# A change to a kernel

A Trainium2 kernel in Tile. Each change is traced through the code before it is run; then its result is given, and at the end why.

## The inputs

From the reference program:

~~~python
D_MODEL = 2048
BATCH = 1
SEQ = 256
DEPTH = 2
N_MIXERS = 2
N_MLSTM = (DEPTH + 1) // 2
N_GDN = DEPTH // 2
CHUNK = 64
EPS = 1e-6
ML_H = 4
ML_DV = D_MODEL // ML_H
ML_DQK = ML_DV // 2
GATE_SOFTCAP = 15.0
GK_H = 16
GV_H = 32
GD_K = 128
GD_V = 128
CONV_K = 4
MEM_LEN = 256
XA_H = 4
XA_DH = 128
D_FF = 4 * D_MODEL
ML_SPLITS = np.cumsum([ML_H * ML_DQK, ML_H * ML_DQK, ML_H * ML_DV, ML_H * ML_DV, ML_H]).tolist()
ML_IN = 2 * ML_H * ML_DQK + 2 * ML_H * ML_DV + 2 * ML_H
GDN_QKV = 2 * GK_H * GD_K + GV_H * GD_V
GDN_SPLITS = np.cumsum([GDN_QKV, GV_H * GD_V, GV_H]).tolist()
GDN_IN = GDN_QKV + GV_H * GD_V + 2 * GV_H
kernel_name = "hybrid_mlstm_gdn_memxattn_sandwich"
_drawn_inputs = setup_inputs
def setup_inputs(seed: int = 0) -> dict:
    key = jax.random.key(seed)
    ks = jax.random.split(key, 24)
    f32 = jnp.float32
    def nrm(k, shape, fan_in):
        return jax.random.normal(k, shape, f32) * (fan_in ** -0.5)
    def gain(k, shape):
        return 1.0 + 0.02 * jax.random.normal(k, shape, f32)
    dt = jnp.exp(jax.random.uniform(ks[20], (N_GDN, GV_H), f32) * (math.log(0.1) - math.log(0.001)) + math.log(0.001))
    return {
        "x": jax.random.normal(ks[0], (BATCH, SEQ, D_MODEL), f32),
        "mem": jax.random.normal(ks[1], (BATCH, MEM_LEN, D_MODEL), f32),
        "norm_g": gain(ks[2], (DEPTH, 6, D_MODEL)),
        "mem_norm_g": gain(ks[3], (D_MODEL,)),
        "w_mem_kv": nrm(ks[4], (D_MODEL, 2 * XA_H * XA_DH), D_MODEL),
        "w_xq": nrm(ks[5], (DEPTH, D_MODEL, XA_H * XA_DH), D_MODEL),
        "w_xo": nrm(ks[6], (DEPTH, XA_H * XA_DH, D_MODEL), XA_H * XA_DH),
        "w_up": nrm(ks[7], (DEPTH, D_MODEL, D_FF), D_MODEL),
        "w_down": nrm(ks[8], (DEPTH, D_FF, D_MODEL), D_FF),
        "mlstm_w_in": nrm(ks[9], (N_MLSTM, D_MODEL, ML_IN), D_MODEL),
        "mlstm_b_gates": jnp.concatenate([0.1 * jax.random.normal(ks[10], (N_MLSTM, ML_H), f32),
                                          3.0 + 3.0 * jax.random.uniform(ks[11], (N_MLSTM, ML_H), f32)], axis=-1),
        "mlstm_head_g": gain(ks[12], (N_MLSTM, ML_H * ML_DV)),
        "mlstm_w_out": nrm(ks[13], (N_MLSTM, ML_H * ML_DV, D_MODEL), ML_H * ML_DV),
        "gdn_w_in": nrm(ks[14], (N_GDN, D_MODEL, GDN_IN), D_MODEL),
        "gdn_conv_w": nrm(ks[15], (N_GDN, CONV_K, GDN_QKV), CONV_K),
        "gdn_a_log": jnp.log(jax.random.uniform(ks[16], (N_GDN, GV_H), f32, 1.0, 16.0)),
        "gdn_dt_bias": dt + jnp.log(-jnp.expm1(-dt)),
        "gdn_norm_g": gain(ks[17], (N_GDN, GD_V)),
        "gdn_w_out": nrm(ks[18], (N_GDN, GV_H * GD_V, D_MODEL), GV_H * GD_V),
    }
def setup_inputs(seed=0):
    import zlib
    import numpy as np
    out = dict(_drawn_inputs(seed))
    spreads = {}
    factors = {}
    for name, (base, spread) in spreads.items():
        noise = np.random.default_rng([zlib.crc32(name.encode()), seed]).standard_normal(out[name].shape)
        drawn = base * np.exp(spread * noise) if base else spread * noise
        out[name] = __import__('jax').numpy.asarray(drawn.astype(out[name].dtype))
    for name, factor in factors.items():
        out[name] = (out[name] * factor).astype(out[name].dtype)
    return out
~~~

## The kernel

This version passes the check below. Parts that the changes do not touch are left out, as marked.

~~~python
from contextlib import ExitStack
import concourse.bass as bass
from concourse import mybir
from concourse.masks import make_identity
from concourse._compat import with_exitstack
F32 = mybir.dt.float32
F32R = mybir.dt.float32r
AF = mybir.ActivationFunctionType
ALU = mybir.AluOpType
AX = mybir.AxisListType
PSUM = bass.MemoryType.PSUM
P = 128
T = 256
D = 2048
KB = D // P
UK = 4
UN = 512
# ... lines 18 to 20 left out
GV_H, GK_H = 32, 16
# ... lines 22 to 31 left out
class Weights:
# ... lines 33 to 38 left out
        self.first, self.n_pair, self.more, self.halves, self.last = 0, 0, None, 0, None
# ... lines 40 to 45 left out
    def add_pair(self, key, w, k0, n0, parts, whole):
        src = w[k0 : k0 + 2 * P, n0 : n0 + 2 * UN]
        self.plan += [(key, src, (part, whole)) for part in parts]
    def after(self, load):
        if self.last:
            self.tc.add_manual_dep(load.ins, self.last.ins.name, mybir.DependencyInfo(
                mybir.DependencyClass.NoSync, mybir.DependencyReason.DATA), reason="issue order")
        self.last = load
# ... lines 54 to 98 left out
    def begin(self, place=None):
# ... lines 100 to 102 left out
        key, src, part = self.plan[self.done]
# ... lines 104 to 120 left out
        for k0 in range(0, kb, hb):
# ... lines 122 to 128 left out
            def split(follow=None, k0=k0, raw=raw):
# ... lines 130 to 133 left out
                if kb == KB and n < P:
                    h_, l_ = ht[:, k0 : k0 + hb, 0:n], ht[:, k0 : k0 + hb, n : 2 * n]
# ... lines 136 to 145 left out
                h_, l_ = ht[:, k0 : k0 + hb, :n], lt[:, k0 : k0 + hb, :n]
# ... lines 147 to 165 left out
def trunk(ctx: ExitStack, tc, x, mem, norm_g, mem_norm_g, w_mem_kv, w_xq, w_xo, w_up, w_down,
# ... lines 167 to 169 left out
    V, S, G, PE = nc.vector, nc.scalar, nc.gpsimd, nc.tensor
# ... lines 171 to 173 left out
    acts = ctx.enter_context(tc.tile_pool(name="acts", bufs=1))
    tmp = ctx.enter_context(tc.tile_pool(name="tmp", bufs=2))
# ... lines 176 to 228 left out
        G.affine_select(out=m, in_=m, compare_op=op, fill=0.0, base=0, pattern=[[mult, P]], channel_multiplier=-mult)
# ... lines 230 to 233 left out
    def behind(ins, *others):
        for o in others:
            tc.add_manual_dep(ins.ins, o.ins.name, mybir.DependencyInfo(
                mybir.DependencyClass.NoSync, mybir.DependencyReason.DATA), reason="issue order")
# ... lines 238 to 250 left out
    def psum(name):
        return ps.tile([P, 512], F32, tag="ps", bufs=3, name=name)
    def acc(name):
        return ps.tile([P, 512], F32, tag="acc", bufs=5, name=name)
    def t256(name, bufs=4):
        return tmp.tile([P, T], F32, tag="t256", bufs=bufs, name=name)
# ... lines 257 to 275 left out
                junk = tmp.tile([P, 512], F32, tag="pair", bufs=3, name="junk")
# ... lines 277 to 287 left out
    def split_into(dst, src, scale=None):
# ... lines 289 to 302 left out
        for i, s_ in enumerate(parts):
# ... lines 304 to 310 left out
        S.activation(dst, src, AF.Sqrt, bias=bias, scale=scale)
        V.reciprocal(dst, dst)
    def spread(dst, col0, col1, other=None):
# ... lines 314 to 326 left out
    def prod_feat(key, srcs, n_fb, evac, wide=True, before=None, lead=None, apart=None, begun=None, slot=None):
        nk = len(srcs)
        by_token = lambda ap, t: ap.rearrange("p (h t x) -> p h t x", h=2, t=2)[:, :, t, :]
        for c0 in range(0, n_fb, 4):
            nf = min(4, n_fb - c0)
            accs, k, last_t = None, 0, first_m if begun else None
            if lead and c0 == 0:
                accs = [acc(f"{key}{f}") for f in range(nf)]
                units = [ws.take(key, 1) for _ in range(2)]
                for t in range(2):
                    for i, (hi, lo, kb, n) in enumerate(units):
                        for j in (0, 2, 1, 3):
                            s_ = srcs[i * UK + j]
# ... lines 340 to 348 left out
            while k < nk:
# ... lines 350 to 371 left out
                for f, j in order:
                    a, kk = accs[f], k + j
                    wh, wl = hi[j][:, f * P : f * P + fw], lo[j][:, f * P : f * P + fw]
                    if wide:
# ... lines 376 to 381 left out
                        m = PE.matmul(a[:fw, T:], wl, srcs[kk][:, 0:T], start=False, stop=(kk == nk - 1),
                                      skip_group_check=True)
# ... lines 384 to 393 left out
    def prod_tall(key, srcs, n_fb, evac, ahead=None, then=None, wide=False, slot=None):
        for f in range(n_fb):
            hi, lo, nk, n = ws.take(key, ahead)
            a = acc(f"{key}{f}")
            for k in range(nk):
                if wide:
                    PE.matmul(a, hi[k], srcs[k][:, :], start=(k == 0), stop=False, skip_group_check=True)
                    m = PE.matmul(a[:, T:], lo[k], srcs[k][:, 0:T], start=False, stop=(k == nk - 1),
                                  skip_group_check=True)
# ... lines 403 to 430 left out
    def prod_tok(key, srcs, n_ch, evac, after=None, post=None, start=None, free=None, split=False, slot=None):
# ... lines 432 to 434 left out
        def fetch(i):
            c, k = steps[i]
            if k == 0:
                if start:
                    start(c)
                for t in range(2):
                    accs[c, t] = acc(f"{key}{c}_{t}")
            units[i] = ws.take(key, 2 if i == 0 and nk == UK else None)
# ... lines 443 to 461 left out
        for p_ in pairs:
            last = p_[-1] == len(steps) - 1
# ... lines 464 to 513 left out
    class Chunk:
        def __init__(self, c):
            self.c = c
        def __getitem__(self, at):
            p, t, s_ = at
# ... lines 519 to 554 left out
    class Post:
# ... lines 556 to 563 left out
        def load_gain(self, ch):
# ... lines 565 to 568 left out
            src = norm_g[self.l : self.l + 1, self.s, ch * 512 : (ch + 1) * 512]
# ... lines 570 to 593 left out
                    self.y3[t] = tmp.tile([P, 512], F32, tag="pair", bufs=3, name="y3")
# ... lines 595 to 620 left out
        def half(self, ch, t):
# ... lines 622 to 624 left out
            for i in (0, 2, 1, 3):
# ... lines 626 to 628 left out
                g_, d, s_ = gain(*self.nxt, kb), self.h[kb], banks[i // 2][:, i % 2 * P : (i % 2 + 1) * P]
# ... lines 630 to 700 left out
    first = []
# ... lines 702 to 729 left out
    last = []
# ... lines 731 to 761 left out
    prod_feat("k_m", mh, XA_H, lambda f, a: join(a, "km", dst=kmT[:, f, :]), begun=next_chunk)
# ... lines 763 to 775 left out
    def h_forms(h):
        j = len(forms)
        full = tmp.tile([P, 2, T], F32, tag="pair", bufs=3, name="full")
# ... lines 779 to 781 left out
        s_ = tmp.tile([P, 4, P], F32, tag="gain", name="ssum")
        if j < 4:
            hl = acts.tile([P, 2, 4, P], F32R, tag=f"y{j}", name=f"s{j}")
            h_, l_ = hl[:, 0], hl[:, 1]
        else:
            h_, l_ = (acts.tile([P, 4, P], F32R, tag=f"u{2 * j + i}", name=f"s{j}_{i}") for i in range(2))
        V.tensor_tensor(s_[:, 0], a21, a22, ALU.add)
        V.tensor_tensor(s_[:, 2], a11, a21, ALU.subtract)
        V.tensor_tensor(s_[:, 1], s_[:, 0], a11, ALU.subtract)
        V.tensor_tensor(s_[:, 3], a12, s_[:, 1], ALU.subtract)
        S.copy(h_, s_)
        V.tensor_tensor(l_, s_, h_, ALU.subtract)
        forms.append((h_, l_))
# ... lines 795 to 806 left out
    V.tensor_tensor(kmT, kmT, rm_b[:, None, :].to_broadcast([P, XA_H, T]), ALU.mult)
# ... lines 808 to 812 left out
    def x_rest(c):
        if todo:
            k, t = todo.pop(0)
            xrms.add(xk[k][:, t, :], t, k)
    def mlstm(sc, h, rms, before):
        rs = Scales(rms.rstd, "ml")
        qk = [acts.tile([P, 2, T], F32, tag=f"u{f}", name=f"qk{f}") for f in range(8)]
        def ev_qk(f, s_, a):
            d, h_ = qk[f][:, s_, :], t256("h_qk")
            with tc.high_priority(offset=URGENT):
                S.copy(d, a[:, 0:T])
                S.copy(h_, a[:, T:])
            return nc.gpsimd.dma_start(d, h_, accum_op=ALU.add)
        vs = {}
        def keep_v(g, banks, part):
            if part == 0:
                vs.update((2 * g + i, sc.tile([P, 2, 512], F32, tag="v", bufs=4, name="v")) for i in range(2))
                vs["m"] = [tmp.tile([P, 512], F32, tag="pair", bufs=3, name=f"m{i}") for i in (1, 6, 7)]
            (c11, c21), (c12, c22) = ([vs[2 * g + i][:, t, :] for t in range(2)] for i in range(2))
            m1, m6, m7 = vs["m"]
            to = (m1, c11, c12, c22, m6, m7, c21)
            for i in ((0, 1, 2), (3, 4, 5, 6))[part]:
                vs["last"] = S.activation(to[i], banks[i], AF.Copy, scale=-1.0 if i == 6 else 1.0)
# ... lines 836 to 843 left out
        form = lambda i, j: tuple(s_[:, i, :] for s_ in forms[j])
# ... lines 845 to 853 left out
        p_ = raw_gates.pop()(end_q)
# ... lines 855 to 857 left out
        S.activation(th, gz, AF.Tanh, scale=1.0 / CAP)
# ... lines 859 to 867 left out
        for f in range(4, KB):
            hi, lo, nk, _ = ws.take("qk")
            a = psum("qk")
            for k in range(nk):
                PE.matmul(a, hi[k], h[k][:, :], start=(k == 0), stop=False, skip_group_check=True)
            for k in range(nk):
                PE.matmul(a[:, T:], lo[k], h[k][:, 0:T], start=False, stop=(k == nk - 1), skip_group_check=True)
            joined = ev_qk(f % 8, f // 8, a)
            for _ in range(1 if f < 11 else 2):
                if rest:
                    d, a = rest.pop(0)
                    behind(nc.gpsimd.dma_start(d, a, accum_op=ALU.add), joined)
            for g, j, part in v_after[f]:
                if (j, part) == (0, 0):
                    banks = [acc(f"m{i}") for i in range(5)] + [psum(f"m{i}") for i in range(5, 7)]
# ... lines 883 to 901 left out
        def mm(*a, **kw):
            behind(PE.matmul(*a, **kw), at[0])
        def sums_of(hd):
            l0, l1 = ls[hd] = t256("l0"), sc.tile([P, P], F32, tag="l1", name="l1")
# ... lines 906 to 908 left out
        def decay(hd):
            (l0, l1), ep = ls.pop(hd), psum("ep")
            mm(ep[:, 0:P], tri_gt, l0[:, 0:P], start=True, stop=False, skip_group_check=True)
            mm(ep[:, P : 2 * P], tri_gt, l1, start=False, stop=False, skip_group_check=True)
            mm(ep[:, 2 * P : 3 * P], tri_gt, l0[:, P:], start=False, stop=False, skip_group_check=True)
            mm(ep[:, 2 * P : 3 * P], ones, l1, start=False, stop=True, skip_group_check=True)
# ... lines 915 to 919 left out
        def scores(hd):
            sp, dm = psum("sp"), dms.pop(hd)
            for blk, st, tt in ((0, 0, 0), (1, 1, 1), (2, 0, 1)):
                for f in range(2):
                    mm(sp[:, blk * P : (blk + 1) * P], qk[hd * 2 + f][:, 1, st * P : (st + 1) * P],
                       qk[hd * 2 + f][:, 0, tt * P : (tt + 1) * P], start=(blk == 0 and f == 0),
                       stop=(f == 1), skip_group_check=True)
# ... lines 927 to 930 left out
        def denom(hd):
            dp = psum("dp")
            for t, blks in ((0, (0,)), (1, (2, 1))):
                for i, b in enumerate(blks):
                    mm(dp[:, 2 * t : 2 * t + 2], pm[hd][:, b, :], ones[:, 0:2], start=(i == 0), stop=(i == len(blks) - 1))
# ... lines 936 to 943 left out
        def scale_v(hd):
            for t in range(2):
                v = vs[hd][:, t, :]
                behind(S.activation(v, v, AF.Copy, scale=rs.tok[:, t : t + 1]), vs["last"])
        def values(hd, f0):
            if f0 == 0:
                sums[hd] = sc.tile([P, T], F32, tag="hs", name="hs")
            for f in (f0, f0 + 1):
                v, c, np_ = vs[hd], f * P, psum("np")
                mm(np_[:, 0:T], v[:, 0, c : c + P], pm[hd][:, 0:3:2, :], start=True, stop=False, skip_group_check=True)
                mm(np_[:, P:T], v[:, 1, c : c + P], pm[hd][:, 1, :], start=False, stop=True, skip_group_check=True)
                S.copy(num[hd][:, f, :], np_[:, 0:T])
                add_square(sums[hd], num[hd][:, f, :], f == 0, V)
        def norm(hd):
            cb = sums[hd, "cb"] = sc.tile([P, 2], F32, tag="cb", name="cb")
            rd_ = rds.pop(hd)
            V.tensor_tensor(cb, token_sums([sums.pop(hd)], "hs", at[0]), rd_, ALU.mult)
# ... lines 961 to 963 left out
        def scale_num(hd):
            cb, cp = sums.pop((hd, "cb")), psum("cp")
# ... lines 966 to 996 left out
    def cross(sc, l, lead):
# ... lines 998 to 1009 left out
        def ev_q(f, b):
            qT = sc.tile([P, T], F32, tag="xq", name="xq")
            join(b, "xq", dst=qT)
            sp = psum("xs")
# ... lines 1014 to 1032 left out
        def attend(f):
            tp = psum("xt")
# ... lines 1035 to 1038 left out
            S.copy(prT, tp.rearrange("p (m t) -> p m t", m=2))
            op = psum("xop")
# ... lines 1041 to 1045 left out
        for halves, others in ((lead.units[1][1:], soft[0]), (ws.begin(), done[1])):
            for half in halves:
                for ins, other in zip(half(), others):
                    behind(ins, other)
# ... lines 1050 to 1052 left out
        def held(a, v):
            behind(a, split_a)
            behind(v, split_v)
# ... lines 1056 to 1062 left out
    class Half:
# ... lines 1064 to 1067 left out
        def evac(self, f, b):
            if f % 4 == 0:
                self.full = self.mp.tile([P, 4, T], F32, tag="u32", bufs=2, name="u32")
            full, h_ = self.full[:, f % 4, :], t256("h_up")
            with tc.high_priority(offset=URGENT):
                S.copy(full, b.t[:, 0:T])
                self.copied = a = S.copy(h_, b.t[:, T:])
# ... lines 1075 to 1083 left out
        def flush(cls, other=None, n=FK):
            now, cls.late = cls.late[:n], cls.late[n:]
            for half, f, all_ in now:
                full = all_[:, f % 4, :]
                a = S.activation(full, full, AF.Relu)
                if other:
                    behind(a, other)
# ... lines 1091 to 1094 left out
        def combos(self, half, all_):
            a = all_.rearrange("p (j i) (t x) -> p j i t x", j=2, t=2)
            (a11, a21), (a12, a22) = ([a[:, :, i, t, :] for t in range(2)] for i in range(2))
            s_ = self.mp.tile([P, 4, 2, P], F32, tag="ssum", name="ssum")
            i = (1, 0, 1, 2, 0, 1, 2, 0, 1, 2, 0, 1, 0, 1)[self.made]
            h_, l_ = (acts.tile([P, 4, 2, P], F32R, tag=f"y{2 + n}", name=f"s{n}") if i == 2 else
                      self.mp.tile([P, 4, 2, P], F32R, tag=f"s{n}{i}", name=f"s{n}") for n in range(2))
            Half.made += 1
            V.tensor_tensor(s_[:, 0], a21, a22, ALU.add)
            V.tensor_tensor(s_[:, 2], a11, a21, ALU.subtract)
            V.tensor_tensor(s_[:, 1], s_[:, 0], a11, ALU.subtract)
            V.tensor_tensor(s_[:, 3], a12, s_[:, 1], ALU.subtract)
            S.copy(h_, s_)
            V.tensor_tensor(l_, s_, h_, ALU.subtract)
            self.forms.append((h_, l_))
        def form(self, i, j):
            h_, l_ = self.forms[j // 2]
            return h_[:, i, j % 2, :], l_[:, i, j % 2, :]
# ... lines 1113 to 1115 left out
    def mlp(l, lead):
        mp_stack = ExitStack()
        mp = ws.tsum = mp_stack.enter_context(tc.tile_pool(name="mp", bufs=1))
# ... lines 1119 to 1121 left out
        prod_feat("up", h, FK, cur.evac, lead=lead)
# ... lines 1123 to 1127 left out
        def send(count, after=None, copied=None):
            for i, n, st in pending[:count]:
                if copied:
                    behind(S.copy(st[:1, 0, 0:1], st[:1, 0, 0:1]), copied)
                known = [k in written for k in range(i, i + n)]
                written.update(range(i, i + n))
                for k, m in ((0, n),) if len(set(known)) == 1 else ((k, 1) for k in range(n)):
                    d = nc.gpsimd.dma_start(sums_d[:, i + k : i + k + m, :], st[:, k : k + m, :],
                                            **(dict(accum_op=ALU.add) if known[k] else {}))
                    if after:
                        behind(d, after)
            del pending[:count]
        def keep(i, tiles, tag=None):
# ... lines 1141 to 1143 left out
            else:
                st = tmp.tile([P, 1, 512], F32, tag="pair", bufs=3, name="kept")
            for q, b in enumerate(tiles):
                S.copy(st[:, q, :], b)
            store(i, n, st)
        def keep_group(g, banks, part):
# ... lines 1150 to 1152 left out
            elif part == 0:
# ... lines 1154 to 1159 left out
        def keep_plain(ch, t, a):
            st = tmp.tile([P, 1, 512], F32, tag="pair", bufs=3, name="kept")
# ... lines 1162 to 1165 left out
            S.copy(st[:, 0, :], a)
            store({(0, 0): 8, (1, 0): 9, (1, 1): 12}[ch, t], 1, st)
            if t and ch:
                V.tensor_tensor(minus[0], minus[0], st, ALU.add)
                store(13, 1, minus.pop())
# ... lines 1171 to 1186 left out
        def half_sums():
            c11, c21, c12, c22 = (y[2 + ch][:, t, :] for ch in range(2) for t in range(2))
            one, two = (tmp.tile([P, 512], F32, tag="gain", name=f"m{i}") for i in (1, 6))
# ... lines 1190 to 1201 left out
            m7 = tmp.tile([P, 512], F32, tag="gain", name="m7")
# ... lines 1203 to 1210 left out
        for c in range(NQ - 1):
            full, half, end = c in FULL, c == FULL[-1] + 1, c == NQ - 2
            nxt = Half(mp, (c + 1) % 2, not end, not end)
            for f in range(FK):
                hi, lo, nk, _ = ws.take("up")
                a = psum("up")
                for k in range(nk):
                    PE.matmul(a, hi[k], h[k][:, :], start=(k == 0), stop=False, skip_group_check=True)
                for k in range(nk):
                    PE.matmul(a[:, T:], lo[k], h[k][:, 0:T], start=False, stop=(k == nk - 1), skip_group_check=True)
# ... lines 1221 to 1225 left out
                elif pending:
                    send(1, copied=nxt.copied)
                if end and f == 4:
                    y.update(zip((0, 1), new_y(0)))
                    kept = [tmp.tile([P, 512], F32, tag="pair", bufs=3, name=f"m{i}") for i in range(7) if i in (0, 4, 5)]
# ... lines 1231 to 1239 left out
                if j == 0 and parts[0] == 0:
                    banks = [acc(f"m{i}") for i in range(5)] + [psum(f"m{i}") for i in range(5, 7)]
# ... lines 1242 to 1272 left out
        def last(ch, t, a):
# ... lines 1274 to 1279 left out
        prod_tok("down", u, 4, last, split=True)
# ... lines 1281 to 1284 left out
        S.activation(e, a, AF.Exp, scale=-1.0)
# ... lines 1286 to 1295 left out
    def gdn(g0, lead):
        h, rms = lead.h, lead.x_rms
        at_d = tc.dram_tile([GV_H // 4, P, 6, 4, P], F32, name="at_d")
# ... lines 1299 to 1302 left out
        v_d = tc.dram_tile([GV_H // 4, P, 2, 512], F32, name="v_d")
# ... lines 1304 to 1306 left out
        nrk = g0.tile([P, 2, GK_H], F32, name="nrk")
        bq = g0.tile([P, 2, GK_H], F32, name="bq")
        def conv(ch, a, dst):
            pad = gp.tile([P, 3 + T], F32, tag="pad", bufs=4, name="pad")
            G.memset(pad[:, 0:3], 0.0)
# ... lines 1312 to 1314 left out
            c = t256("cv")
# ... lines 1316 to 1318 left out
            S.activation(dst, c, AF.Silu)
# ... lines 1320 to 1324 left out
        def store_v(c):
            for t in range(2):
                vp = psum("vp")
# ... lines 1328 to 1330 left out
                S.copy(o_, vp)
                nc.gpsimd.dma_start(v_d[c, :, t, :], o_)
        gp_stack = ExitStack()
        gp = gp_stack.enter_context(tc.tile_pool(name="gp", bufs=1))
        with tc.tile_pool(name="gd1", bufs=1) as sc:
            dtb = sc.tile([P, 32], F32, name="dtb")
            nc.scalar.dma_start(dtb, gdn_dt_bias[0:1].to_broadcast([P, 32]))
            na = sc.tile([P, 32], F32, name="na")
            nc.scalar.dma_start(na, gdn_a_log[0:1].to_broadcast([P, 32]))
            z = sc.tile([P, 2, 64], F32, name="ab_z")
            def gates():
                p_ = prod_few("ab", h)
# ... lines 1343 to 1349 left out
                for t in range(2):
                    V.scalar_tensor_tensor(g[:, t, :], z[:, t, 32:64], -1.0, na, ALU.mult, ALU.mult)
                p_ = psum("suf")
# ... lines 1353 to 1367 left out
            def load_rows(grp):
                rows_of[grp] = []
                for tt in range(2):
                    r_ = acts.tile([P, 4, P], F32, tag=f"u{8 + grp % 2 * 2 + tt}", name="grow")
                    src = g_d[grp * 4 : grp * 4 + 4, tt * P : (tt + 1) * P]
                    nc.gpsimd.dma_start(r_, src.unsqueeze(0).to_broadcast([P, 4, P]))
                    rows_of[grp].append(r_)
            def decays(grp, other):
                dm = [acts.tile([P, 2, 3, P], F32, tag=f"y{grp % 2 * 2 + i}", name="gdm") for i in range(2)]
                gr = rows_of.pop(grp)
                for kh in range(2):
                    for v2 in range(2):
                        hh = kh * 2 + v2
                        hv = grp * 4 + hh
                        for tt in range(2):
                            behind(V.tensor_scalar(dm[kh][:, v2, tt, :], gr[tt][:, hh, :], cum[:, tt, hv : hv + 1],
                                                   cml[:, tt, hv : hv + 1], ALU.min, ALU.subtract), other)
                        behind(V.tensor_scalar(dm[kh][:, v2, 2, :], gr[1][:, hh, :], sufb[:, hv : hv + 1], None,
                                               ALU.add), other)
                    S.activation(dm[kh], dm[kh], AF.Exp)
                if grp + 2 < GV_H // 4:
                    load_rows(grp + 2)
                return dm
            qks, rks, later = {}, {}, []
            def prod_q(c):
# ... lines 1393 to 1397 left out
                if c:
                    prod_tall("gq", h, 4, ev, wide=True, slot=lambda m: turn(m, later.pop(0) if later else []))
                else:
                    prod_feat("gq", h, 4, ev, lead=lead)
                    behind(S.activation(na, na, AF.Exp), lead.last_a)
# ... lines 1403 to 1405 left out
            def turn(m, todo):
                at_m[:] = [m]
                while todo:
                    do, *args = todo.pop(0)
                    do(*args)
            def g_mm(*a, **kw):
                behind(PE.matmul(*a, **kw), at_m[0])
# ... lines 1413 to 1416 left out
            def l2_sums(c, i0):
                sp = l2["sp"] = l2["sp"] if i0 else psum("l2")
                for i in (i0, i0 + 1):
                    sq = l2.pop(i)
# ... lines 1421 to 1429 left out
                V.tensor_scalar(nrk[:, :, c * 4 : c * 4 + 4], rk, -1.0, None, ALU.mult)
# ... lines 1431 to 1435 left out
            def pair(c, g, kh):
                grp = 2 * c + g
                dm, at = gdms[grp]
                i = g * 2 + kh
                t_, rk = qks[grp // 2][i], rks[grp // 2]
                gm = sc.tile([P, 2, 3, P], F32, tag="gm", bufs=2, name="gm")
                p0, p1 = psum("g0"), psum("g1")
                g_mm(p0, t_[:, 0, 0:P], t_.rearrange("p a t -> p (a t)"), start=True, stop=True)
                g_mm(p1[:, 0:T], t_[:, 0, P:], t_[:, :, P:], start=True, stop=True)
# ... lines 1445 to 1450 left out
                for v2 in range(2):
                    hh = kh * 2 + v2
                    ends[:] = [V.tensor_tensor(at[:, :, hh, :].rearrange("p (a b) i -> p a b i", a=2), gm,
                                               dm[kh][:, v2, :, :][:, None, :, :].to_broadcast([P, 2, 3, P]), ALU.mult)]
                if kh == 0:
                    return
                nc.gpsimd.dma_start(at_d[grp], at)
                for tt in range(2):
                    base = (tt * GV_H + grp * 4) * 2
                    for b in range(4):
                        r_ = slice(b * 32, b * 32 + 32)
                        nc.gpsimd.dma_start(a_d[base : base + 8, b % 2].rearrange("(g c) j i -> c j g i", c=2)[b // 2],
                                            at[r_, tt, :, r_])
            def early_z(c):
# ... lines 1465 to 1468 left out
                turns = [[(squares_of, c, 0)], [], [], [(l2_sums, c, 0), (squares_of, c, 2)], [(l2_sums, c, 2)],
                         [(decay, c, 0), (pair, c, 0, 0)], [(pair, c, 0, 1)], [(decay, c, 1), (pair, c, 1, 0)],
                         [(pair, c, 1, 1)]]
# ... lines 1472 to 1474 left out
                prod_tok("gz", h, 1, ev, slot=lambda m: turn(m, turns.pop(0)))
# ... lines 1476 to 1480 left out
                    cum, cml, sufb = gates()
                    load_rows(0)
                    load_rows(1)
                early_z(c)
            prod_v(0, lambda m: turn(m, later.pop(0) if later else []))
            prod_v(1)
            store_v(0)
            p_ = psum("rkT")
            PE.transpose(p_[:32, 0:P], nrk.rearrange("p t h -> p (t h)"), ident)
            rkt = sc.tile([32, P], F32, name="rkt")
            V.tensor_scalar(rkt, p_[:32, 0:P], -1.0, None, ALU.mult)
            for v2 in range(2):
                nc.gpsimd.dma_start(rk_d[:, v2, :], rkt)
        with tc.tile_pool(name="gd2", bufs=1) as sc:
            def solve():
                rki = sc.tile([P, 2, 1, 32], F32, name="rki")
                nc.gpsimd.dma_start(rki, rk_d.rearrange("r v (c i) -> (r v c) i", c=2))
                tm = sc.tile([P, 2, 32, 32], F32, name="tm")
                tn = [acts.tile([P, 32, 32], F32, tag=f"y{2 + i}", name="tnt") for i in range(2)]
                clear = G.memset(tm, 0.0)
                G.memset(tm.rearrange("p s c i -> p s (c i)")[:, :, 0:1024:33], 1.0)
                work = g0.tile([P, 2560], F32, tag="at", name="solve_w")
                am = work[:, 0:2048].rearrange("p (s j i) -> p s j i", s=2, j=32)
                pv = work[:, 2048:].rearrange("p (s c) -> p s c", s=2)
                d_ = nc.gpsimd.dma_start(work[:, 0:2048], a_d.rearrange("p s j i -> p (s j i)"))
                behind(clear, d_)
                after = yield
                behind(V.tensor_tensor(am, am, rki.to_broadcast([P, 2, 32, 32]), ALU.mult), after)
                for s in range(31):
                    n, w = 31 - s, s + 1
                    p_ = pv[:, :, 0 : w * n].rearrange("p s (c i) -> p s c i", i=n)
                    m = V.tensor_tensor(p_, tm[:, :, 0:w, s : s + 1].to_broadcast([P, 2, w, n]),
                                        am[:, :, s : s + 1, s + 1 :].to_broadcast([P, 2, w, n]), ALU.mult)
                    behind(m, after)
                    V.tensor_tensor(tm[:, :, 0:w, s + 1 :], tm[:, :, 0:w, s + 1 :], p_, ALU.subtract)
                    after = yield
                nc.gpsimd.dma_start(t_d, tm)
                for i in range(2):
                    V.tensor_copy(tn[i], tm[:, i].rearrange("p c i -> p i c"))
                    nc.gpsimd.dma_start(tn_d[:, i], tn[i])
            solver = solve()
            next(solver)
            for c in range(2, 8):
                prod_v(c)
                n = steps.get(c, 0)
                try:
                    for i in range(n):
                        solver.send(padded[i * 4 // n - 4])
                except StopIteration:
                    pass
                store_v(c - 1)
# ... lines 1532 to 1560 stand in the diff
                    nc.gpsimd.dma_start(zss[grp], z_d[grp - 4])
            def together(m, first):
                if first:
                    behind(m, first)
                return first or m
# ... lines 1566 to 1620 stand in the diff
                        for hh in range(4):
                            PE.matmul(cp[:, hh * P : (hh + 1) * P], aa[:, 2, hh, :], w[:, 0, hh * P : (hh + 1) * P],
                                      start=(hh == 0), stop=(hh == 3), skip_group_check=True)
                        for kh in range(2):
                            s_ = slice(kh * T, kh * T + T)
                            hk = grp * 2 + kh
                            V.scalar_tensor_tensor(vt[:, 1, s_], cp[:, s_], nrk[:, 1, hk : hk + 1], vt[:, 1, s_],
                                                   ALU.mult, ALU.add)
                        load_ab(grp + 1, 0)
                    wp = psum("wp")
                    for hh in range(4):
                        PE.matmul(wp[:, hh * P : (hh + 1) * P], tf[:, tt, hh, :], vt[:, tt, hh * P : (hh + 1) * P],
                                  start=(hh == 0), stop=(hh == 3), skip_group_check=True)
                    S.copy(w[:, tt, :], wp)
                ops = []
                ss = sc.tile([P, 2, 4], F32, tag="ss", bufs=2, name="ss")
                for tt in range(2):
                    op = psum("op")
                    for hh in range(4):
                        for st in range(tt + 1):
                            PE.matmul(op[:, hh * P : (hh + 1) * P], aq[:, 1 if st else tt * 2, hh, :],
                                      w[:, st, hh * P : (hh + 1) * P], start=(hh == 0 and st == 0),
                                      stop=(hh == 3 and st == tt), skip_group_check=True)
                    sq = tmp.tile([P, 4, P], F32, tag="pair", bufs=3, name="osq")
                    S.activation(sq, op.rearrange("p (h e) -> p h e", h=4), AF.Square)
                    V.tensor_reduce(ss[:, tt, :], sq, AX.X, ALU.add)
                    ops.append(op)
                load_ab(grp + 1, 1)
                for tt in range(2):
                    sv = ss[:, tt, :].rearrange("p (k v) -> p k v", k=2)
                    V.scalar_tensor_tensor(sv, sv, 1.0 / 128, bq[:, tt, grp * 2 : grp * 2 + 2].unsqueeze(2).to_broadcast(
                        [P, 2, 2]), ALU.mult, ALU.add)
                S.sqrt(ss, ss)
                V.reciprocal(ss, ss)
                for tt in range(2):
                    for hh in range(4):
                        s_ = slice(hh * P, (hh + 1) * P)
                        V.scalar_tensor_tensor(zs[:, tt, s_], ops[tt][:, s_], ss[:, tt, hh : hh + 1], zs[:, tt, s_],
                                               ALU.mult, ALU.mult)
                tps, lead_ = [psum("otp") for _ in range(2)], None
                for i in (3, 1, 2, 0):
                    for t in (1, 0):
                        lead_ = together(PE.transpose(tps[i % 2][:, i // 2 * T + t * P : i // 2 * T + (t + 1) * P],
                                                      zs[:, t, i * P : (i + 1) * P], ident), lead_)
                for i in (3, 2, 1, 0):
                    split_into(ys[i], tps[i % 2][:, i // 2 * T : (i // 2 + 1) * T], cols[:, COL_GDN : COL_GDN + 1])
                load_z(grp + 1)
            def gate(g4):
                zs = acts.tile([P, 2, 512], F32, tag=f"y{g4 % 2}", name="zs")
                prod_tok("gz", h, 1, lambda ch, t, a: S.activation(zs[:, t, :], a, AF.Silu, scale=rs.tok[:, t : t + 1]))
                return zs
# ... lines 1672 to 1681 left out
            def later(ch):
                core(4 + ch, zss.pop(4 + ch), y2[ch * 4 : ch * 4 + 4])
# ... lines 1684 to 1686 left out
    for l in range(2):
        if l == 0:
            with tc.tile_pool(name="ml", bufs=2) as sc:
                y, post = mlstm(sc, h0, xrms, x_rest)
            ts_stack.close()
        else:
            ws.first = 400
            with tc.tile_pool(name="g0", bufs=1) as g0:
                y, post = gdn(g0, lead)
            ws.first = 0
        with tc.tile_pool(name="wx", bufs=1) as wx:
            key, free = (("g_out", (("u", 8), ("u", 0))), ("m_out", (("h", 8), ("u", 0))))[l == 0]
            lead = out_proj(key, y, post, free, l == 1, wx)
            with tc.tile_pool(name="xa", bufs=2) as sc:
# ... lines 1701 to 1721 left out
~~~

## The check

Each version is built for the chip and then run in the instruction-level simulator with its race detector on. The run must end, and the outputs must be finite and agree with the reference within bounds. A version can fail by a data race, a semaphore race, a deadlock, NaN or inf, wrong values, a read of memory that it has not written, or a refusal by the build. The simulator fills memory that was never written with NaN and refuses most reads of bytes that still belong to an earlier tile. Tile gives a tile its slot at its first write; tiles of one tag take their slots in the order in which the code first writes them, while other ready work may be reordered; a deadlock over slots is found when the kernel is built.

## Change 1, to the kernel above

~~~diff
--- before.py
+++ after.py
@@ -1532,29 +1532,51 @@
         gp_stack.close()
         with tc.tile_pool(name="gd3", bufs=1) as sc:
             tfs = [sc.tile([P, 2, 4, P], F32, name=f"tf{i}") for i in range(2)]
-            tns = [sc.tile([P, 2, 4, 64], F32, name=f"tn{i}") for i in range(2)]
+            tls, x32s = ([sc.tile([P, 4, 32], F32, name=f"{n}{i}") for i in range(2)] for n in ("tl", "x32_"))
+            tns = [sc.tile([P, 4, 64], F32, name=f"tn{i}") for i in range(2)]
             for tf, tn in zip(tfs, tns):
                 G.memset(tf, 0.0)
-                G.memset(tn[0:32, :, :, 32:], 0.0)
+                for c2 in range(2):
+                    G.memset(tn[c2 * 64 : c2 * 64 + 32, :, 32:], 0.0)
+            B = [slice(b * 32, b * 32 + 32) for b in range(4)]
+            nr32, nr64 = (sc.tile([P, GK_H], F32, name=f"nr{n}") for n in (32, 64))
+            for dst, tt, b in ((1, 0, 1), (3, 0, 3), (2, 1, 1), (0, 1, 3)):
+                V.tensor_copy(nr32[B[dst]], nrk[B[b], tt, :])
+            V.tensor_copy(nr64[64:, :], nrk[64:, 0, :])
+            V.tensor_copy(nr64[0:64, :], nrk[64:, 1, :])
             ab = g0.tile([P, 6, 4, P], F32, tag="at", name="ab")
+            x64s = [ab[:, 1, i * 2 : i * 2 + 2, :].rearrange("p a (b i) -> p (a b) i", b=2) for i in range(2)]
+            for x64 in x64s:
+                G.memset(x64[B[1], :, 0:32], 0.0)
             half = [slice(c2 * 64, c2 * 64 + 64) for c2 in range(2)]
             vs, zss = {}, {}
             def load(grp):
                 vs[grp] = sc.tile([P, 2, 512], F32, tag="vt", bufs=2, name="vt")
-                tf, tn = tfs[grp % 2], tns[grp % 2]
+                tf, tn, tl, x32, x64 = (t[grp % 2] for t in (tfs, tns, tls, x32s, x64s))
+                fetch = nc.gpsimd.dma_start
+                for c2 in range(2):
+                    fetch(x32[B[3 - 2 * c2]], at_d[grp][B[2 * c2], 1, :, B[2 * c2 + 1]])
+                fetch(x64[64:], at_d[grp][0:64, 1, :, 64:])
                 for tt in range(2):
                     base = (tt * GV_H + grp * 4) * 2
                     for c2 in range(2):
                         for i in range(2):
-                            r_, c_ = slice(c2 * 64 + i * 32, c2 * 64 + i * 32 + 32), slice(i * 32, i * 32 + 32)
+                            b = c2 * 2 + i
                             t_, n_ = (d[base : base + 8, i].rearrange("(g c) j i -> c j g i", c=2)[c2] for d in (t_d, tn_d))
-                            nc.gpsimd.dma_start(tf[r_, tt, :, r_], t_)
-                            if c2 == 0 or i == 0:
-                                nc.gpsimd.dma_start(tn[r_, tt, :, c_], n_)
-                nc.gpsimd.dma_start(vs[grp], v_d[grp])
+                            if i == 0:
+                                fetch(tl[B[3 - b if tt else b]], n_)
+                            elif tt:
+                                fetch(x32[B[3 - b]], t_)
+                            if c2 == 0:
+                                fetch(tn[B[tt * 2 + i], :, B[i]], n_)
+                            elif tt:
+                                fetch(x64[B[i], :, B[i]], t_)
+                            fetch(tf[B[b], tt, :, B[b]], t_)
+                fetch(vs[grp], v_d[grp])
             def load_ab(grp, i):
                 if grp < GV_H // 4:
-                    nc.gpsimd.dma_start(ab[:, i * 3 : i * 3 + 3], at_d[grp][:, i * 3 : i * 3 + 3])
+                    s_ = slice(3, 6) if i else slice(0, 3, 2)
+                    nc.gpsimd.dma_start(ab[:, s_], at_d[grp][:, s_])
             def load_z(grp):
                 if 4 <= grp < GV_H // 4:
                     zss[grp] = sc.tile([P, 2, 512], F32, tag="zs", name="zs")
@@ -1566,55 +1588,64 @@
             def core(grp, zs, ys):
                 if grp + 1 < GV_H // 4:
                     load(grp + 1)
-                vt, tf, tn = vs.pop(grp), tfs[grp % 2], tns[grp % 2]
+                vt = vs.pop(grp)
+                tf, tn, tl, x32, x64 = (t[grp % 2] for t in (tfs, tns, tls, x32s, x64s))
                 aa, aq = ab[:, 0:3], ab[:, 3:6]
                 w = vt
-                q1 = [slice(c2 * 64, c2 * 64 + 32) for c2 in range(2)]
-                q2 = [slice(c2 * 64 + 32, c2 * 64 + 64) for c2 in range(2)]
+                at_p = []
+                def mm(out, l_, r_, first, last):
+                    m = PE.matmul(out, l_, r_, start=first, stop=last, skip_group_check=True)
+                    behind(m, *at_p)
+                    at_p[:] = [m]
+                def scaled(name, src, nr, n):
+                    na_ = t256(name)
+                    V.tensor_tensor(na_[:, 0 : 4 * n].rearrange("p (k i) -> p k i", k=2),
+                                    src[:, 0 : 4 * n].rearrange("p (k i) -> p k i", k=2),
+                                    nr[:, grp * 2 : grp * 2 + 2].unsqueeze(2).to_broadcast([P, 2, 2 * n]), ALU.mult)
+                    return na_
                 np_ = psum("np")
-                for tt in range(2):
-                    for hh in range(4):
-                        for c2 in range(2):
-                            c = (tt * 4 + hh) * 32
-                            PE.matmul(np_[q2[c2], c : c + 32], aa[q1[c2], tt, hh, q2[c2]], tn[q1[c2], tt, hh, 0:32],
-                                      start=(tt == 0 and hh == 0), stop=(tt == 1 and hh == 3), skip_group_check=True)
-                na_ = t256("na")
-                for c2 in range(2):
-                    V.tensor_tensor(na_[q2[c2]].rearrange("p (t k i) -> p t k i", t=2, k=2),
-                                    np_[q2[c2], 0:T].rearrange("p (t k i) -> p t k i", t=2, k=2),
-                                    nrk[q2[c2], :, grp * 2 : grp * 2 + 2].unsqueeze(3).to_broadcast([32, 2, 2, 64]),
-                                    ALU.mult)
-                xp, lead_ = psum("xp"), None
-                for tt in range(2):
-                    for hh in range(4):
-                        c = (tt * 4 + hh) * 32
-                        at_end = dict(start=(tt == 0 and hh == 0), stop=(tt == 1 and hh == 3), skip_group_check=True)
-                        for c2 in (1, 0):
-                            t2 = tf[q2[c2], tt, hh, q2[c2]]
-                            lead_ = together(PE.matmul(xp[q1[c2], c : c + 32], na_[q2[c2], c : c + 32], t2, **at_end), lead_)
-                        together(PE.matmul(xp[q2[0], c : c + 32], tf[q2[0], tt, hh, q2[0]], na_[q2[0], c : c + 32], **at_end),
-                                 lead_)
-                x4 = lambda r_: xp[r_, 0:T].rearrange("p (t h i) -> p t h i", t=2, h=4)
-                V.tensor_copy(tn[q2[0], :, :, 0:32], x4(q2[0]))
-                for c2 in range(2):
-                    S.copy(tf[q1[c2], :, :, q2[c2]], x4(q1[c2]))
+                for hh in range(4):
+                    c, ends_ = slice(hh * 32, hh * 32 + 32), (hh == 0, hh == 3)
+                    for c2 in range(2):
+                        mm(np_[B[2 - 2 * c2], c], x32[B[3 - 2 * c2], hh, :], tl[B[3 - 2 * c2], hh, :], *ends_)
+                    for c2 in range(2):
+                        mm(np_[B[2 * c2 + 1], c], aa[B[2 * c2], 0, hh, B[2 * c2 + 1]], tl[B[2 * c2], hh, :], *ends_)
+                na_ = scaled("na", np_, nr32, 32)
+                at_p.clear()
+                xp = psum("xp")
+                for hh in range(4):
+                    c, d, first, last = slice(hh * 32, hh * 32 + 32), slice(P + hh * 32, P + hh * 32 + 32), hh == 0, hh == 3
+                    up = lambda b: tf[B[b], 0, hh, B[b]]
+                    mm(xp[B[1], c], na_[B[0], c], x32[B[0], hh, :], first, last)
+                    mm(xp[B[2], c], na_[B[3], c], up(3), first, last)
+                    mm(xp[B[0], c], na_[B[1], c], up(1), first, last)
+                    mm(xp[B[3], c], na_[B[2], c], x32[B[2], hh, :], first, last)
+                    mm(np_[B[1], d], up(1), na_[B[1], c], first, last)
+                    mm(np_[B[2], d], x32[B[2], hh, :], na_[B[2], c], first, last)
+                x4 = lambda b: xp[B[b], 0:P].rearrange("p (h i) -> p h i", h=4)
+                n4 = lambda b: np_[B[b], P:T].rearrange("p (h i) -> p h i", h=4)
+                V.tensor_copy(tn[B[1], :, 0:32], n4(1))
+                V.tensor_copy(tn[B[3], :, 0:32], n4(2))
+                V.tensor_copy(tf[B[2], 0, :, B[3]], x4(2))
+                V.tensor_copy(x64[B[0], :, B[1]], x4(1))
+                V.tensor_copy(tf[B[2], 1, :, B[3]], x4(1))
+                S.copy(tf[B[0], 0, :, B[1]], x4(0))
+                S.copy(tf[B[0], 1, :, B[1]], x4(3))
                 np_ = psum("np")
                 xp = psum("xp")
+                at_p.clear()
+                for hh in range(4):
+                    c, ends_ = slice(hh * 64, hh * 64 + 64), (hh == 0, hh == 3)
+                    mm(np_[half[0], c], x64[half[1], hh, :], tn[half[1], hh, :], *ends_)
+                    mm(np_[half[1], c], aa[half[0], 0, hh, half[1]], tn[half[0], hh, :], *ends_)
+                na_ = scaled("na", np_, nr64, 64)
+                at_p.clear()
+                for hh in range(4):
+                    c, ends_ = slice(hh * 64, hh * 64 + 64), (hh == 0, hh == 3)
+                    mm(xp[half[1], c], na_[half[0], c], x64[half[0], hh, :], *ends_)
+                    mm(xp[half[0], c], na_[half[1], c], tf[half[1], 0, hh, half[1]], *ends_)
                 for tt in range(2):
-                    for hh in range(4):
-                        c = (tt * 4 + hh) * 64
-                        PE.matmul(np_[half[1], c : c + 64], aa[half[0], tt, hh, half[1]], tn[half[0], tt, hh, :],
-                                  start=(tt == 0 and hh == 0), stop=(tt == 1 and hh == 3), skip_group_check=True)
-                na_ = tmp.tile([P, 512], F32, tag="pair", bufs=3, name="na")
-                V.tensor_tensor(na_[half[1]].rearrange("p (t k i) -> p t k i", t=2, k=2),
-                                np_[half[1]].rearrange("p (t k i) -> p t k i", t=2, k=2),
-                                nrk[half[1], :, grp * 2 : grp * 2 + 2].unsqueeze(3).to_broadcast([64, 2, 2, P]), ALU.mult)
-                for tt in range(2):
-                    for hh in range(4):
-                        c = (tt * 4 + hh) * 64
-                        PE.matmul(xp[half[0], c : c + 64], na_[half[1], c : c + 64], tf[half[1], tt, hh, half[1]],
-                                  start=(tt == 0 and hh == 0), stop=(tt == 1 and hh == 3), skip_group_check=True)
-                S.copy(tf[half[0], :, :, half[1]], xp[half[0]].rearrange("p (t h i) -> p t h i", t=2, h=4))
+                    S.copy(tf[half[0], tt, :, half[1]], xp[half[tt], 0:T].rearrange("p (h i) -> p h i", h=4))
                 for tt in range(2):
                     if tt == 1:
                         cp = psum("cp")
~~~

### Trace

1. The diff, in order.
 - Tiles: adds `tls`, `x32s` ([P,4,32], two each); halves `tns` to [P,4,64]; zeroes `tn` at partitions 0-31 and 64-95.
 - Adds `B`, `nr32`, `nr64` from `nrk`; adds `x64s`, views of `ab[:, 1]`, with a memset.
 - `load`: new fetches of `at_d`, `t_d`, `tn_d` into `x32`, `x64`, `tl`, `tn`, `tf`.
 - `load_ab`: for i=0 takes indices 0 and 2 only.
 - `core`: 32-row level and 64-row level rewritten with `mm`, `scaled`, PSUM tag `ps` (`np_`, `xp`, twice), tag `t256`, copies that change partition.

2. Views and slots. `ab[:, 1, i*2:i*2+2, :]` is [P,2,128]; strides 128 and 64 merge into [P,4,64]. Parity 0 takes slots 0-1 of index 1 and parity 1 slots 2-3, so they are disjoint. Does anything else touch `ab[:, 1]`? `load_ab` now writes 0, 2 and 3-5; `core` reads `aa[..., 0, ...]`, `aa[:, 2, hh, :]` and `aq` (3-5). No old reader of index 1 is left in the printed lines.

3. First write of `ab` is now the GpSimd memset. Tag "at" in `g0` is shared with `work`, whose last accesses are the solver's. Could the memset hold the GpSimd queue against something the solver needs? The solver's `tm`/`tn` DMAs are earlier in program order, and its last use of `work` is a VectorE read needing nothing later on that queue. No cycle appears.

4. Coverage of `load`, by hand. tt=0: `tl[B0]` (b=0), `tl[B2]` (b=2); tt=1: `tl[B3]`, `tl[B1]`. All four quadrants filled. `x32`: `B3` gets rows B0, columns B1 of `at_d` index 1; `B1` gets rows B2, columns B3; for tt=1, b=1 goes to `B2` and b=3 to `B0`. `tn`: `B[tt*2+i], :, B[i]` for c2=0, so B0..B3 diagonals. `x64[0:64]`: two diagonals from tt=1, b=2,3; `x64[B1, :, 0:32]` zeroed once; `x64[B0, :, B1]` left for `core`. `x64[64:]` gets rows 0-63, columns 64-127 of index 1. Shapes are [32,4,32] or [64,4,64] on both sides. No byte is unfilled once `core` writes its blocks.

5. Refill hazard: `core(grp)` calls `load(grp+1)`, which writes the other parity, last read in `core(grp-1)`. Tile orders the refills behind those reads through the tile accesses. The zeros of `tn[B0]`, `tn[B2]`, `x64[B1]` are never overwritten by a later load.

6. First level. c2=0: `np_[B2]` from row group B3 is tt=1, first half; `np_[B1]` from B0 is tt=0, first half. c2=1: `np_[B0]` from B1 is tt=1, second half; `np_[B3]` from B2 is tt=0, second half. Do the scales match? `nr32`: B1 from (B1,0), B3 from (B3,0), B2 from (B1,1), B0 from (B3,1). They match. `scaled` reads all 128 partitions of columns 0-127, and each quadrant has four 32-column writes.

7. Products. `xp[B1]` = `na_[B0]` with `x32[B0]`: tt=1, T block 3. `xp[B2]` = `na_[B3]`, `up(3)`: tt=0, block 3. `xp[B0]` = `na_[B1]`, `up(1)`. `xp[B3]` = `na_[B2]`, `x32[B2]`: tt=1, block 1. `np_[B1,d]` and `np_[B2,d]` give the transposed-side products of tt=0 and tt=1. Destinations: `x4(2)` to `tf[B2,0,:,B3]`, `x4(1)` to `x64[B0,:,B1]` and `tf[B2,1,:,B3]`, `x4(0)` to `tf[B0,0]`, `x4(3)` to `tf[B0,1]`, `n4(1)` to `tn[B1]`, `n4(2)` to `tn[B3]`. Each goes to its own tt and half. The lambdas are called before `np_` and `xp` are rebound.

8. PSUM flags and row tiles. The Trainium skill's PSUM page says a start clears bits over the bank on the quadrants written only, and that writes from different row tiles of one tiling mode collide when they access one bank and quadrant at the same time. In level one, quadrants B0,B1,B2,B3 of `np_` come from rows B1,B0,B3,B2: one row tile each. Starts at hh=0 occur once per quadrant; hh=1..3 meet clear bits and overwrite new columns. The suspicion: `np_[B1, d]` later comes from row B1, after row B0 wrote that quadrant, and `np_[B2, d]` from row B2 after B3. Can they overlap? Their operand `na_` is written by VectorE, which read `np_` after the first matmuls finished, so the data dependency separates them. The second start clears bits but not data, and columns 0-127 have already been read.

9. `xp` is evacuated by VectorE (B2, B1) and ScalarE (B0, B3) in one bank: different quadrants, and Tile serializes same-bank pairs of engines anyway. The order chain `at_p` follows code order on the one TensorE queue, and is cleared between levels, so no reversed edge arises.

10. Second level. `np_[half0]` = `x64[half1]` with `tn[half1]`: tt=1. `np_[half1]` = `aa[half0,0,hh,half1]` with `tn[half0]`: tt=0. `nr64[64:]` is tt=0 and `nr64[0:64]` is `nrk[64:, 1]`: match. `xp[half1]` uses `x64[half0]` (T of tt=1, second half), `xp[half0]` uses `tf[half1,0,hh,half1]`. The copies take `xp[half[tt]]` into `tf[half0,tt,:,half1]`. Column offsets reach 4·64 = 256, which fits a 512-column bank and `t256`. Again one row tile per quadrant.

11. Slots of tag `ps` (3): `np_`, `xp`, `np_` take three; the second `xp` waits for the first `np_`, whose last reads are the `n4` copies, before it in the chain. There are four tiles, as before. `t256` has four slots and the two `na_` are short-lived.

12. Legality. Matmul operands share start partitions (B3/B3, B0/B0, 64/64). Copies between quadrants have one input each; the VectorE page models input and output start quadrants separately, and its different-quadrant hang concerns two SBUF inputs. `scaled` has one PSUM and one SBUF input. GpSimd touches only SBUF. The stepped slice 0:3:2 gives [P,2,4,P] on both sides.

13. Space: the old `tns` took 4096 bytes; the new `tls`, `x32s` and `tns` take 1024+1024+2048 = 4096. `nr32` and `nr64` add 64 bytes each. The growth is small.

14. Weighing. No operand is unwritten, no tt or half is swapped, and the scale vectors agree. The riskiest new access is the second use of `np_` columns 128-255 from another row tile; it closes by `na_ = scaled("na", np_, nr32, 32)` standing between. Remaining doubt lies in the partition-moving copies and the left-out calls of `load(0)`. The forecast is a pass.

Verdict before the run: it passes the check (chance of passing: 83 in 100).

### Result

The version passed the check.

## Why change 1 passed

A near version read memory that it had not written, or went out of bounds:

~~~text
RuntimeError: Attempt to read data for sbuf tensor ab_16811 (id: 2401) accessed memory that's potentially conflicting with
  - solve_w_15070 (line 1502, id: 2206)
~~~

From that version to this one:

~~~diff
--- before.py
+++ after.py
@@ -1547,4 +1547,6 @@
             ab = g0.tile([P, 6, 4, P], F32, tag="at", name="ab")
             x64s = [ab[:, 1, i * 2 : i * 2 + 2, :].rearrange("p a (b i) -> p (a b) i", b=2) for i in range(2)]
+            for x64 in x64s:
+                G.memset(x64[B[1], :, 0:32], 0.0)
             half = [slice(c2 * 64, c2 * 64 + 64) for c2 in range(2)]
             vs, zss = {}, {}
~~~

The easiest place to break is the lower-left block of `x64`. `mm(xp[half[1], c], na_[half[0], c], x64[half[0], hh, :], *ends_)` reads all of partitions 0-63. `load` fills the two diagonal blocks there, and `V.tensor_copy(x64[B[0], :, B[1]], x4(1))` fills the upper right. `x64[B[1], :, 0:32]` must be zero, and only `G.memset(x64[B[1], :, 0:32], 0.0)` writes it.

It then stays zero: `load_ab` with i=0 now takes `slice(0, 3, 2)`, so index 1 of `ab` belongs to `x64s` alone.

The near version lacks that memset, and its run stopped on a read of `ab` that met `solve_w`. Both are `g0` tiles of tag "at". Index 1 of `ab` is elements 512-1023, inside `work[:, 0:2048]`, so without the memset those bytes were still the solver's. The message does not name the reading instruction; it is likely this matmul.

The rule comes from the check and the message: most reads of bytes still belonging to an earlier tile are refused. In the kernel before the change, `tf`, cleared by `G.memset(tf, 0.0)`, was that operand. A chip would likely have multiplied leftover solver values (not run).

The trace in hindsight. The forecast was right. Step 4 decided it: it listed every writer of `x64` and gave the lower-left block to the memset ("zeroed once"); steps 2 and 5 showed that nothing later overwrites that block of `ab`. Step 14 ranked the later writes to `np_` columns 128-255 as the riskiest access, while the near run broke at that zero block. The 4096 bytes old and new, the four `ps` tiles and the quadrant pairs all hold. The doubts about the partition-moving copies and the left-out first call of `load` are settled for the simulator only.

To carry over. When an operand moves from a zeroed tile into a view of a tile whose slot held another tile, list the blocks that each matmul reads and find a writer under the new name for each, structural zeros included; then check that no later load overwrites those zeros.
